# A change to a kernel

A Trainium2 kernel in Tile. Each change is traced through the code before it is run; then its result is given, and at the end why.

## The inputs

From the reference program:

~~~python
D_MODEL = 2048
BATCH = 1
SEQ = 256
DEPTH = 1
HEAD_DIM = 128
N_HEADS = D_MODEL // HEAD_DIM
N_HEADS_SB = N_HEADS // 2
N_HEADS_DIL = N_HEADS - N_HEADS_SB
D_SB = N_HEADS_SB * HEAD_DIM
D_DIL = N_HEADS_DIL * HEAD_DIM
QKV_WIDTH = 3 * (D_SB + D_DIL)
DILATED_BRANCHES = ((128, 1), (512, 4), (2048, 16))
QUERY_BLOCK = 128
D_FF = 5504
CONV_WIDTH = 3
ROPE_THETA = 10000.0
RMS_EPS = 1e-6
kernel_name = 'hybrid_stickbreaking_dilated_convffn_layer'
_drawn_inputs = setup_inputs
def setup_inputs(seed: int = 0) -> dict:
    key = jax.random.key(seed)
    ks = jax.random.split(key, 16)
    f32 = jnp.float32
    def gain(k, n):
        return 1.0 + 0.05 * jax.random.normal(k, (DEPTH, n), f32)
    return {
        'x': jax.random.normal(ks[0], (BATCH, SEQ, D_MODEL), f32),
        'pre_mix_gain': gain(ks[1], D_MODEL),
        'post_mix_gain': gain(ks[2], D_MODEL),
        'pre_ffn_gain': gain(ks[3], D_MODEL),
        'post_ffn_gain': gain(ks[4], D_MODEL),
        'w_in': jax.random.normal(ks[5], (DEPTH, D_MODEL, QKV_WIDTH), f32) * D_MODEL ** -0.5,
        'sb_out_gain': gain(ks[6], D_SB),
        'dil_out_gain': gain(ks[7], D_DIL),
        'w_out': jax.random.normal(ks[8], (DEPTH, D_SB + D_DIL, D_MODEL), f32) * (D_SB + D_DIL) ** -0.5,
        'w_up': jax.random.normal(ks[9], (DEPTH, D_MODEL, 2 * D_FF), f32) * D_MODEL ** -0.5,
        'conv_w': jax.random.normal(ks[10], (DEPTH, CONV_WIDTH, 2 * D_FF), f32) * CONV_WIDTH ** -0.5,
        'conv_b': 0.02 * jax.random.normal(ks[11], (DEPTH, 2 * D_FF), f32),
        'w_down': jax.random.normal(ks[12], (DEPTH, D_FF, D_MODEL), f32) * D_FF ** -0.5,
    }
def setup_inputs(seed=0):
    import zlib
    import numpy as np
    out = dict(_drawn_inputs(seed))
    spreads = {}
    factors = {'conv_b': 3.435}
    for name, (base, spread) in spreads.items():
        noise = np.random.default_rng([zlib.crc32(name.encode()), seed]).standard_normal(out[name].shape)
        drawn = base * np.exp(spread * noise) if base else spread * noise
        out[name] = __import__('jax').numpy.asarray(drawn.astype(out[name].dtype))
    for name, factor in factors.items():
        out[name] = (out[name] * factor).astype(out[name].dtype)
    return out
~~~

## The kernel

This version passes the check below.

~~~python
from contextlib import ExitStack
import numpy as np
import concourse.bass as bass
import concourse.tile as tile
from concourse import mybir
from concourse._compat import with_exitstack
F32 = mybir.dt.float32
F32R = mybir.dt.float32r
BF16 = mybir.dt.bfloat16
AF = mybir.ActivationFunctionType
ALU = mybir.AluOpType
PSUM = bass.MemoryType.PSUM
P = 128
D = 2048
S = 256
KT = D // P
NH = 16
DFF = 5504
FT = DFF // P
EPS = 1e-6
RAW_BUFS = 5
SCALE = 128.0 ** -0.5
NEG = -1e30
C_ID, C_TRI, C_LNC, C_COS, C_SIN, C_MSK, C_END = 0, 128, 256, 640, 896, 1152, 1280
P_PRE, P_HEAD, P_FFN, P_CW, P_CB, P_END = 0, 16, 32, 48, 48 + 258, 48 + 258 + 86
@with_exitstack
def layer_kernel(ctx: ExitStack, tc: tile.TileContext, a, out: bass.AP):
    nc = tc.nc
    V, A, T, G = nc.vector, nc.scalar, nc.tensor, nc.gpsimd
    cpool = ctx.enter_context(tc.tile_pool(name="cpool", bufs=1))
    wpool = ctx.enter_context(tc.tile_pool(name="wpool", bufs=3))
    small = ctx.enter_context(tc.tile_pool(name="small", bufs=4))
    ps_mm = ctx.enter_context(tc.tile_pool(name="ps_mm", bufs=4, space=PSUM))
    ps_at = ctx.enter_context(tc.tile_pool(name="ps_at", bufs=4, space=PSUM))
    HALF = 1024
    def load(src, w):
        raws = []
        for lo in range(0, w, HALF):
            n = min(HALF, w - lo)
            raw = wpool.tile([P, n], F32, tag="raw", name="raw", bufs=RAW_BUFS, padded_shape=[P, HALF])
            nc.sync.dma_start(raw, src[:, lo:lo + n])
            raws.append(raw)
        return raws
    def split(raws):
        parts = []
        for raw in raws:
            n = raw.shape[1]
            wh = wpool.tile([P, n], F32R, tag="wh", name="wh", bufs=4, padded_shape=[P, HALF])
            wl = wpool.tile([P, n], F32R, tag="wl", name="wl", bufs=4, padded_shape=[P, HALF])
            A.copy(wh, raw)
            V.tensor_tensor(wl, raw, wh.bitcast(F32), op=ALU.subtract)
            parts.append((wh, wl))
        return parts
    def mm_stationary(ps, parts, hi, lo):
        for i, (wh, wl) in enumerate(parts):
            for j in range(8):
                k = 8 * i + j
                ws = wh[:, j * P:(j + 1) * P]
                T.matmul(ps, ws, hi[:, k, :], start=(k == 0), stop=False)
                T.matmul(ps, ws, lo[:, k, :], start=False, stop=False)
            for j in range(8):
                k = 8 * i + j
                T.matmul(ps, wl[:, j * P:(j + 1) * P], hi[:, k, :], start=False, stop=(k == KT - 1))
    def mm_moving(ps, parts, hi, lo, k0, first, last):
        for i, (wh, wl) in enumerate(parts):
            n = wh.shape[1] // 512
            for t in range(2):
                ts = slice(t * P, (t + 1) * P)
                for j in range(n):
                    k = k0 + 2 * i + j
                    ws = wh[:, j * 512:(j + 1) * 512]
                    T.matmul(ps[t], hi[:, k, ts], ws, start=(first and i == 0 and j == 0), stop=False)
                    T.matmul(ps[t], lo[:, k, ts], ws, start=False, stop=False)
                for j in range(n):
                    k = k0 + 2 * i + j
                    T.matmul(ps[t], hi[:, k, ts], wl[:, j * 512:(j + 1) * 512], start=False,
                             stop=(last and i == len(parts) - 1 and j == n - 1))
    def rstd_of(v, n):
        l = small.tile([P, n], F32, tag=f"rl{n}", name="rl")
        A.activation(l, v, AF.Ln)
        r0 = small.tile([P, n], F32, tag=f"r0{n}", name="r0")
        A.activation(r0, l, AF.Exp, scale=-0.5)
        q = small.tile([P, n], F32, tag=f"rq{n}", name="rq")
        V.tensor_tensor(q, r0, r0, op=ALU.mult)
        V.tensor_tensor(q, q, v, op=ALU.mult)
        V.tensor_scalar(q, q, -0.5, 1.5, op0=ALU.mult, op1=ALU.add)
        r = small.tile([P, n], F32, tag=f"rr{n}", name="rr")
        V.tensor_tensor(r, r0, q, op=ALU.mult)
        return r
    chunks = []
    for g in range(4):
        for kq in range(4):
            chunks.append(("v", g, kq, a["w_v"][g, kq], 2048))
        for h in range(4 * g, 4 * g + 4):
            for s in range(2):
                chunks.append(("qk", h, s, a["w_qk"][h, s], 2048))
    for c0, c1 in ((0, 1), (2, 3)):
        for c, kqs in ((c0, (0, 1, 2)), (c1, (0, 1, 2)), (c0, (3,)), (c1, (3,))) if c0 == 0 else ((2, (0, 1, 2, 3)), (3, (0, 1, 2, 3))):
            for kq in kqs:
                chunks.append(("out", c, kq, a["w_o"][c, kq], 2048))
    for j in range(FT):
        for s in range(2):
            chunks.append(("up", j, s, a["w_up"][j, s], 2048))
    NDK = (FT + 3) // 4
    for c in range(4):
        for kq in range(NDK):
            n = min(4, FT - 4 * kq)
            chunks.append(("down", c, kq, a["w_dn"][c, :, kq * 2048:kq * 2048 + n * 512], n * 512))
    raws, parts_of = {}, {}
    LOADS, SPLITS = 2, 1
    def ahead(i):
        while len(raws) < min(len(chunks), i + 1 + LOADS):
            j = len(raws)
            raws[j] = load(chunks[j][3], chunks[j][4])
        while len(parts_of) < min(len(chunks), i + 1 + SPLITS):
            j = len(parts_of)
            parts_of[j] = split(raws[j])
        return parts_of[i]
    par = cpool.tile([P, P_END], F32, name="par")
    A.dma_start(par, a["par"])
    cst = cpool.tile([P, C_END], F32, name="cst")
    x1 = cpool.tile([P, 2, D], F32, name="x1")
    hT = [cpool.tile([P, KT, S], F32R, tag=f"hT{i}", name=f"hT{i}") for i in range(2)]
    ident = cst[:, C_ID:C_ID + P]
    phA = tc.tile_pool(name="phA", bufs=2)
    apool = phA.__enter__()
    mix = [apool.tile([P, NH, S], F32R, name=f"mix{i}", bufs=1) for i in range(2)]
    mg = apool.tile([P, 2, D], F32, name="mg", bufs=1)
    gbc = apool.tile([P, D], F32, name="gbc", bufs=1)
    raws[0] = None
    for p4 in range(4):
        xt = wpool.tile([P, 4, S], F32, tag="raw", name="xt", bufs=RAW_BUFS)
        nc.sync.dma_start(xt, a["xT"][:, p4 * 4 * S:(p4 + 1) * 4 * S].rearrange("p (k s) -> p k s", k=4))
        if p4 == 0:
            raws[0] = load(chunks[0][3], chunks[0][4])
        for j in range(4):
            k = 4 * p4 + j
            gp = par[:, P_PRE + k:P_PRE + k + 1]
            A.activation(hT[0][:, k, :], xt[:, j, :], AF.Copy, scale=gp)
            V.scalar_tensor_tensor(hT[1][:, k, :], xt[:, j, :], gp, hT[0][:, k, :].bitcast(F32), op0=ALU.mult, op1=ALU.subtract)
    A.dma_start(cst, a["cst"])
    A.dma_start(x1, a["x"].rearrange("(t p) d -> p t d", p=P))
    negones = cpool.tile([P, P], F32, name="negones")
    G.memset(negones, -1.0)
    ones = cpool.tile([P, P], F32, name="ones")
    G.memset(ones, 1.0)
    idb = cpool.tile([P, P], BF16, name="idb")
    mskb = cpool.tile([P, P], BF16, name="mskb")
    G.tensor_copy(idb, ident)
    G.tensor_copy(mskb, cst[:, C_MSK:C_MSK + P])
    ss = small.tile([P, 2], F32, tag="ssx", name="ssx", bufs=1)
    for t in range(2):
        A.activation(mg[:, t, :], x1[:, t, :], AF.Square, accum_out=ss[:, t:t + 1])
    v0 = small.tile([P, 2], F32, tag="vx", name="vx", bufs=1)
    V.tensor_scalar(v0, ss, 1.0 / D, EPS, op0=ALU.mult, op1=ALU.add)
    r0_ = rstd_of(v0, 2)
    rstd1 = cpool.tile([P, 2], F32, name="rstd1")
    V.tensor_copy(rstd1, r0_)
    def along_rows(r, name):
        ps = ps_at.tile([P, S], F32, tag="at", name=name)
        for t in range(2):
            dg = small.tile([P, P], F32, tag="diag", name="diag", bufs=1)
            V.tensor_scalar(dg, ident, r[:, t:t + 1], None, op0=ALU.mult)
            T.matmul(ps[:, t * P:(t + 1) * P], ones, dg, start=True, stop=True)
        return ps
    rB = apool.tile([P, 2, S], F32, name="rB", bufs=1)
    rps = along_rows(rstd1, "rps")
    V.tensor_scalar(rB[:, 0, :], rps, SCALE, None, op0=ALU.mult)
    V.tensor_copy(rB[:, 1, :], rps)
    cosR = apool.tile([P, 2, S], F32, name="cosR", bufs=1)
    sinR = apool.tile([P, 2, S], F32, name="sinR", bufs=1)
    for s in range(2):
        V.tensor_tensor(cosR[:, s, :], cst[:, C_COS:C_COS + S], rB[:, s, :], op=ALU.mult)
        V.tensor_tensor(sinR[:, s, :], cst[:, C_SIN:C_SIN + S], rB[:, s, :], op=ALU.mult)
    vts = {}
    def finish_head(h, at, den):
        vt = vts[h // 4]
        hc = slice((h % 4) * P, (h % 4 + 1) * P)
        po = ps_at.tile([P, 2, P], F32, tag="at", name="po")
        T.matmul(po[:, 0, :], at[:, 0:P], vt[:, 0, hc], start=True, stop=True)
        T.matmul(po[:, 1, :], at[:, P:2 * P], vt[:, 0, hc], start=True, stop=False)
        T.matmul(po[:, 1, :], at[:, 2 * P:3 * P], vt[:, 1, hc], start=False, stop=True)
        hs = small.tile([P, 2], F32, tag="hs", name="hs")
        for t in range(2):
            jk = apool.tile([P, P], F32, tag="jk", name="jk")
            A.activation(jk, po[:, t, :], AF.Square, accum_out=hs[:, t:t + 1])
        v = small.tile([P, 2], F32, tag="hv", name="hv")
        if den is None:
            V.tensor_scalar(v, hs, 1.0 / P, EPS, op0=ALU.mult, op1=ALU.add)
        else:
            e2 = small.tile([P, 2], F32, tag="e2", name="e2")
            V.scalar_tensor_tensor(e2, den, EPS, den, op0=ALU.mult, op1=ALU.mult)
            V.scalar_tensor_tensor(v, hs, 1.0 / P, e2, op0=ALU.mult, op1=ALU.add)
        r = rstd_of(v, 2)
        on = apool.tile([P, 2, P], F32, tag="on", name="on")
        for t in range(2):
            V.tensor_scalar(on[:, t, :], po[:, t, :], r[:, t:t + 1], None, op0=ALU.mult)
        yield
        pt = ps_at.tile([P, S], F32, tag="at", name="pt")
        for t in range(2):
            T.transpose(pt[:, t * P:(t + 1) * P], on[:, t, :], ident)
        gp = par[:, P_HEAD + h:P_HEAD + h + 1]
        A.activation(mix[0][:, h, :], pt, AF.Copy, scale=gp)
        V.scalar_tensor_tensor(mix[1][:, h, :], pt, gp, mix[0][:, h, :].bitcast(F32), op0=ALU.mult, op1=ALU.subtract)
    def stick_head(h, ps):
        qk = apool.tile([P, 2, S], F32, tag="qk", name="qk", bufs=3)
        V.tensor_tensor(qk, ps, rB, op=ALU.mult)
        yield
        z = ps_at.tile([P, 3 * P], F32, tag="at", name="z")
        T.matmul(z[:, 0:S], qk[:, 1, 0:P], qk[:, 0, :], start=True, stop=False, skip_group_check=True)
        T.matmul(z[:, S:3 * P], qk[:, 1, P:S], qk[:, 0, P:S], start=False, stop=False, skip_group_check=True)
        T.matmul(z[:, 0:P], idb, mskb, start=False, stop=False, skip_group_check=True)
        T.matmul(z[:, S:3 * P], idb, mskb, start=False, stop=True, skip_group_check=True)
        e = apool.tile([P, 3 * P], F32, tag="t15", name="e", bufs=3)
        A.activation(e, z, AF.Abs)
        A.activation(e, e, AF.Exp, scale=-1.0)
        A.activation(e, e, AF.Ln, bias=1.0)
        sp = apool.tile([P, 3 * P], F32, tag="t15", name="sp", bufs=3)
        V.scalar_tensor_tensor(sp, z, 0.0, e, op0=ALU.max, op1=ALU.add)
        yield
        T.matmul(z, cst[:, C_TRI:C_TRI + P], sp, start=False, stop=False, skip_group_check=True)
        T.matmul(z[:, P:S], negones, sp[:, S:3 * P], start=False, stop=True, skip_group_check=True)
        at = apool.tile([P, 3 * P], F32, tag="atw", name="atw", bufs=3)
        A.activation(at, z, AF.Exp)
        yield
        yield from finish_head(h, at, None)
    def dilated_head(h, ps):
        rot = apool.tile([P, 2, S], F32, tag="t2", name="rot", bufs=3)
        A.copy(rot[0:64], ps[64:128])
        A.copy(rot[64:128], ps[0:64])
        qk = apool.tile([P, 2, S], F32, tag="qk", name="qk", bufs=3)
        V.tensor_tensor(qk, ps, cosR, op=ALU.mult)
        V.tensor_tensor(rot, rot, sinR, op=ALU.mult)
        V.tensor_tensor(qk, qk, rot, op=ALU.add)
        yield
        z = ps_at.tile([P, 3 * P], F32, tag="at", name="z")
        T.matmul(z[:, 0:P], qk[:, 0, 0:P], qk[:, 1, 0:P], start=True, stop=True)
        T.matmul(z[:, P:3 * P], qk[:, 0, P:S], qk[:, 1, :], start=True, stop=True)
        sm = apool.tile([P, 3 * P], F32, tag="t15", name="sm", bufs=3)
        m = small.tile([P, 2], F32, tag="m", name="m")
        den = small.tile([P, 2], F32, tag="den", name="den")
        for t, cs in ((0, slice(0, P)), (1, slice(P, 3 * P))):
            V.tensor_tensor_reduce(sm[:, cs], z[:, cs], cst[:, C_LNC + cs.start:C_LNC + cs.stop], scale=1.0, scalar=NEG,
                                   op0=ALU.add, op1=ALU.max, accum_out=m[:, t:t + 1])
        V.tensor_scalar(m, m, -1.0, None, op0=ALU.mult)
        for t, cs in ((0, slice(0, P)), (1, slice(P, 3 * P))):
            A.activation(sm[:, cs], sm[:, cs], AF.Exp, bias=m[:, t:t + 1], accum_out=den[:, t:t + 1])
        yield
        pt = ps_at.tile([P, 3 * P], F32, tag="at", name="ptw")
        for i in range(3):
            T.transpose(pt[:, i * P:(i + 1) * P], sm[:, i * P:(i + 1) * P], ident)
        at = apool.tile([P, 3 * P], F32, tag="atw", name="atw", bufs=3)
        A.copy(at, pt)
        yield
        yield from finish_head(h, at, den)
    class Rows:
        def __init__(self, dst, name):
            self.dst = dst
            self.ss = small.tile([P, 2, 4], F32, tag="ss" + name, name="ss" + name, bufs=1)
        def take(self, ps, t, c):
            cs = slice(c * 512, (c + 1) * 512)
            V.tensor_tensor(self.dst[:, t, cs], ps, gbc[:, cs], op=ALU.mult)
            jk = wpool.tile([P, 512], BF16, tag="jks", name="jks", bufs=1)
            A.activation(jk, ps, AF.Square, accum_out=self.ss[:, t, c:c + 1])
        def rstd(self):
            v = small.tile([P, 2], F32, tag="rv", name="rv")
            for t in range(2):
                jk = small.tile([P, 4], F32, tag="rj", name="rj")
                V.tensor_scalar(jk, self.ss[:, t, :], 1.0 / D, EPS, op0=ALU.mult, op1=ALU.add, accum_out=v[:, t:t + 1])
            return rstd_of(v, 2)
    active = []
    def step():
        for gen in list(active):
            if next(gen, "end") == "end":
                active.remove(gen)
    mm = {}
    rows = None
    up_u = {}
    r2B = None
    yt = None
    phB = None
    conv = None
    for i, (kind, p, s, _, w) in enumerate(chunks):
        parts = ahead(i)
        if kind == "v":
            if s == 0:
                mm["v"] = [ps_mm.tile([P, 512], F32, tag="mm", name="mmv") for _ in range(2)]
            mm_moving(mm["v"], parts, hT[0], hT[1], 4 * s, s == 0, s == 3)
            if s == 3:
                vts[p] = apool.tile([P, 2, 512], F32, tag="vt", name="vt")
                for t in range(2):
                    A.activation(vts[p][:, t, :], mm["v"][t], AF.Copy, scale=rstd1[:, t:t + 1])
        elif kind == "qk":
            if s == 0:
                mm["qk"] = ps_mm.tile([P, 2, S], F32, tag="mm", name="mmqk")
            mm_stationary(mm["qk"][:, s, :], parts, hT[0], hT[1])
            if s == 1:
                active.append(stick_head(p, mm["qk"]) if p < 8 else dilated_head(p, mm["qk"]))
        elif kind == "out":
            if s == 0:
                mm["out", p] = [ps_mm.tile([P, 512], F32, tag="mm", name="mmo") for _ in range(2)]
                if rows is None:
                    nc.sync.dma_start(gbc, a["gpost"][0:1, :].partition_broadcast(P))
                    rows = Rows(mg, "o")
            mm_moving(mm["out", p], parts, mix[0], mix[1], 4 * s, s == 0, s == 3)
            if s == 3:
                for t in range(2):
                    rows.take(mm["out", p][t], t, p)
            if p == 3 and s == 3:
                r = rows.rstd()
                for c in range(4):
                    cs = slice(c * 512, (c + 1) * 512)
                    for t in range(2):
                        V.scalar_tensor_tensor(x1[:, t, cs], mg[:, t, cs], r[:, t:t + 1], x1[:, t, cs], op0=ALU.mult, op1=ALU.add)
                    for b in range(2):
                        pt = ps_at.tile([P, 2, S], F32, tag="at", name="pth")
                        for j in range(2):
                            k = 4 * c + 2 * b + j
                            for t in range(2):
                                T.transpose(pt[:, j, t * P:(t + 1) * P], x1[:, t, k * P:(k + 1) * P], ident)
                        for j in range(2):
                            k = 4 * c + 2 * b + j
                            gp = par[:, P_FFN + k:P_FFN + k + 1]
                            A.activation(hT[0][:, k, :], pt[:, j, :], AF.Copy, scale=gp)
                            V.scalar_tensor_tensor(hT[1][:, k, :], pt[:, j, :], gp, hT[0][:, k, :].bitcast(F32),
                                                   op0=ALU.mult, op1=ALU.subtract)
                ss2 = small.tile([P, 2], F32, tag="ssx", name="ss2", bufs=1)
                for t in range(2):
                    A.activation(mg[:, t, :], x1[:, t, :], AF.Square, accum_out=ss2[:, t:t + 1])
                v2 = small.tile([P, 2], F32, tag="vx", name="v2", bufs=1)
                V.tensor_scalar(v2, ss2, 1.0 / D, EPS, op0=ALU.mult, op1=ALU.add)
                r2 = rstd_of(v2, 2)
                r2B = cpool.tile([P, S], F32, name="r2B")
                V.tensor_copy(r2B, along_rows(r2, "r2ps"))
                phA.__exit__(None, None, None)
                phB = ctx.enter_context(tc.tile_pool(name="phB", bufs=2))
                yt = [phB.tile([P, FT, S], F32R, name=f"yt{i}", bufs=1) for i in range(2)]
        elif kind == "up":
            ps = ps_mm.tile([P, S], F32, tag="mm", name="mmu")
            mm_stationary(ps, parts, hT[0], hT[1])
            f = FT * s + p
            cw = lambda n: par[:, P_CW + 3 * f + n:P_CW + 3 * f + n + 1]
            u = phB.tile([P, S], F32, tag="u", name="u")
            V.tensor_tensor(u, ps, r2B, op=ALU.mult)
            cv = phB.tile([P, S], F32, tag=f"cv{s}", name="cv")
            A.activation(cv, u, AF.Identity, scale=cw(2), bias=par[:, P_CB + f:P_CB + f + 1])
            V.scalar_tensor_tensor(cv[:, 1:], u[:, :S - 1], cw(1), cv[:, 1:], op0=ALU.mult, op1=ALU.add)
            V.scalar_tensor_tensor(cv[:, 2:], u[:, :S - 2], cw(0), cv[:, 2:], op0=ALU.mult, op1=ALU.add)
            if s == 0:
                A.activation(cv, cv, AF.Gelu_apprx_tanh)
                conv = cv
            else:
                V.tensor_tensor(cv, conv, cv, op=ALU.mult)
                A.copy(yt[0][:, p, :], cv)
                V.tensor_tensor(yt[1][:, p, :], cv, yt[0][:, p, :].bitcast(F32), op=ALU.subtract)
        else:
            if s == 0:
                mm["dn"] = [ps_mm.tile([P, 512], F32, tag="mm", name="mmd") for _ in range(2)]
                if p == 0:
                    gbc = cpool.tile([P, D], F32, tag="hT1", name="gbc2", padded_shape=[P, KT * S])
                    nc.sync.dma_start(gbc, a["gpost"][1:2, :].partition_broadcast(P))
                    fg = cpool.tile([P, 2, D], F32, tag="hT0", name="fg")
                    rows = Rows(fg, "d")
            mm_moving(mm["dn"], parts, yt[0], yt[1], 4 * s, s == 0, s == NDK - 1)
            if s == NDK - 1:
                for t in range(2):
                    rows.take(mm["dn"][t], t, p)
                if p == 3:
                    r = rows.rstd()
                    for c in range(4):
                        cs = slice(c * 512, (c + 1) * 512)
                        for t in range(2):
                            V.scalar_tensor_tensor(fg[:, t, cs], fg[:, t, cs], r[:, t:t + 1], x1[:, t, cs], op0=ALU.mult, op1=ALU.add)
                            nc.sync.dma_start(out[t * P:(t + 1) * P, cs], fg[:, t, cs])
        step()
def _constants():
    f32 = np.float32
    c = np.zeros((P, C_END), f32)
    i = np.arange(P)
    c[:, C_ID:C_ID + P] = np.eye(P, dtype=f32)
    c[:, C_TRI:C_TRI + P] = np.where(i[:, None] >= i[None, :], f32(-1), f32(0))
    q, k = np.arange(S)[:, None], np.arange(S)[None, :]
    d = q - k
    n = np.zeros((S, S), np.int64)
    for window, dil in ((128, 1), (512, 4), (2048, 16)):
        n += (d >= 0) & (d % dil == 0) & (d // dil <= window // dil)
    ln = np.where(n > 0, np.log(np.maximum(n, 1)), NEG).astype(f32)
    c[:, C_LNC:C_LNC + P] = ln[:P, :P]
    c[:, C_LNC + P:C_LNC + 3 * P] = ln[P:, :]
    inv = f32(10000.0) ** (-np.arange(0, P, 2, dtype=f32) / f32(P))
    ang = np.arange(S, dtype=f32)[None, :] * inv[:, None].astype(f32)
    c[:, C_COS:C_COS + S] = np.concatenate([np.cos(ang), np.cos(ang)], 0)
    c[:, C_SIN:C_SIN + S] = np.concatenate([-np.sin(ang), np.sin(ang)], 0)
    c[:, C_MSK:C_MSK + P] = np.where(i[:, None] >= i[None, :], f32(NEG), f32(0))
    return c
def _laid_out(inp):
    x = np.asarray(inp["x"])[0]
    w_in = np.asarray(inp["w_in"])[0]
    blk = w_in.reshape(KT, P, 48, P).transpose(2, 1, 0, 3)
    q = np.concatenate([blk[0:8], blk[24:32]], 0)
    k = np.concatenate([blk[8:16], blk[32:40]], 0)
    wv = w_in.reshape(4, 4, P, 12, 512).transpose(3, 0, 2, 1, 4)
    cols = lambda v, n: np.asarray(v).reshape(n, P).T
    heads = np.concatenate([np.asarray(inp["sb_out_gain"])[0], np.asarray(inp["dil_out_gain"])[0]])
    par = np.concatenate([
        cols(inp["pre_mix_gain"], KT), cols(heads, NH), cols(inp["pre_ffn_gain"], KT),
        np.asarray(inp["conv_w"])[0].reshape(3, 2 * FT, P).transpose(2, 1, 0).reshape(P, 6 * FT),
        cols(inp["conv_b"], 2 * FT)], 1)
    arrays = {
        "x": x,
        "xT": x.T.reshape(KT, P, S).transpose(1, 0, 2).reshape(P, KT * S),
        "w_qk": np.stack([q, k], 1).reshape(NH, 2, P, 2048),
        "w_v": np.concatenate([wv[4:6], wv[10:12]], 0).reshape(4, 4, P, 2048),
        "w_o": np.asarray(inp["w_out"])[0].reshape(4, 4, P, 4, 512).transpose(3, 0, 2, 1, 4).reshape(4, 4, P, 2048),
        "w_up": np.asarray(inp["w_up"])[0].reshape(KT, P, 2, FT, P).transpose(3, 2, 1, 0, 4).reshape(FT, 2, P, 2048),
        "w_dn": np.asarray(inp["w_down"])[0].reshape(FT, P, 4, 512).transpose(2, 1, 0, 3).reshape(4, P, FT * 512),
        "par": par,
        "gpost": np.concatenate([np.asarray(inp["post_mix_gain"]), np.asarray(inp["post_ffn_gain"])], 0),
        "cst": _constants(),
    }
    return {n: np.ascontiguousarray(v) for n, v in arrays.items()}
def kernel(**inputs):
    import concourse.bacc as bacc
    from concourse.bass_utils import run_bass_kernel_spmd
    nc = bacc.Bacc("TRN2", target_bir_lowering=False, num_devices=1)
    arrays = _laid_out(inputs)
    aps = {n: nc.dram_tensor(f"in_{n}", v.shape, F32, kind="ExternalInput").ap() for n, v in arrays.items()}
    out = nc.dram_tensor("out_0", (S, D), F32, kind="ExternalOutput").ap()
    with tile.TileContext(nc) as tc:
        layer_kernel(tc, aps, out)
    r = run_bass_kernel_spmd(nc, [{f"in_{n}": v for n, v in arrays.items()}], core_ids=[0])
    return np.asarray(r.results[0]["out_0"]).reshape(1, S, D)
~~~

## The check

Each version is built for the chip and then run in the instruction-level simulator with its race detector on. The run must end, and the outputs must be finite and agree with the reference within bounds. A version can fail by a data race, a semaphore race, a deadlock, NaN or inf, wrong values, a read of memory that it has not written, or a refusal by the build. The simulator fills memory that was never written with NaN and refuses most reads of bytes that still belong to an earlier tile. Tile gives a tile its slot at its first write; tiles of one tag take their slots in the order in which the code first writes them, while other ready work may be reordered; a deadlock over slots is found when the kernel is built.

## Change 1, to the kernel above

~~~diff
--- before.py
+++ after.py
@@ -33,10 +33,10 @@
     ps_mm = ctx.enter_context(tc.tile_pool(name="ps_mm", bufs=4, space=PSUM))
     ps_at = ctx.enter_context(tc.tile_pool(name="ps_at", bufs=4, space=PSUM))
     HALF = 1024
-    def load(src, w):
+    def load(src, w, piece=HALF):
         raws = []
-        for lo in range(0, w, HALF):
-            n = min(HALF, w - lo)
+        for lo in range(0, w, piece):
+            n = min(piece, w - lo)
             raw = wpool.tile([P, n], F32, tag="raw", name="raw", bufs=RAW_BUFS, padded_shape=[P, HALF])
             nc.sync.dma_start(raw, src[:, lo:lo + n])
             raws.append(raw)
@@ -62,19 +62,21 @@
                 k = 8 * i + j
                 T.matmul(ps, wl[:, j * P:(j + 1) * P], hi[:, k, :], start=False, stop=(k == KT - 1))
     def mm_moving(ps, parts, hi, lo, k0, first, last):
+        k1 = k0
         for i, (wh, wl) in enumerate(parts):
             n = wh.shape[1] // 512
             for t in range(2):
                 ts = slice(t * P, (t + 1) * P)
                 for j in range(n):
-                    k = k0 + 2 * i + j
+                    k = k1 + j
                     ws = wh[:, j * 512:(j + 1) * 512]
                     T.matmul(ps[t], hi[:, k, ts], ws, start=(first and i == 0 and j == 0), stop=False)
                     T.matmul(ps[t], lo[:, k, ts], ws, start=False, stop=False)
                 for j in range(n):
-                    k = k0 + 2 * i + j
+                    k = k1 + j
                     T.matmul(ps[t], hi[:, k, ts], wl[:, j * 512:(j + 1) * 512], start=False,
                              stop=(last and i == len(parts) - 1 and j == n - 1))
+            k1 += n
     def rstd_of(v, n):
         l = small.tile([P, n], F32, tag=f"rl{n}", name="rl")
         A.activation(l, v, AF.Ln)
@@ -106,18 +108,22 @@
         for kq in range(NDK):
             n = min(4, FT - 4 * kq)
             chunks.append(("down", c, kq, a["w_dn"][c, :, kq * 2048:kq * 2048 + n * 512], n * 512))
-    raws, parts_of = {}, {}
+    raws, parts_of, between = {}, {}, {}
     LOADS, SPLITS = 2, 1
     def ahead(i):
         while len(raws) < min(len(chunks), i + 1 + LOADS):
             j = len(raws)
+            if j in between:
+                nc.sync.dma_start(*between[j])
             raws[j] = load(chunks[j][3], chunks[j][4])
         while len(parts_of) < min(len(chunks), i + 1 + SPLITS):
             j = len(parts_of)
             parts_of[j] = split(raws[j])
         return parts_of[i]
+    A.preload_act_table_set("natural_log_exp_and_others")
+    gpre = cpool.tile([P, KT], F32, name="gpre")
+    A.dma_start(gpre, a["par"][:, P_PRE:P_PRE + KT])
     par = cpool.tile([P, P_END], F32, name="par")
-    A.dma_start(par, a["par"])
     cst = cpool.tile([P, C_END], F32, name="cst")
     x1 = cpool.tile([P, 2, D], F32, name="x1")
     hT = [cpool.tile([P, KT, S], F32R, tag=f"hT{i}", name=f"hT{i}") for i in range(2)]
@@ -127,35 +133,40 @@
     mix = [apool.tile([P, NH, S], F32R, name=f"mix{i}", bufs=1) for i in range(2)]
     mg = apool.tile([P, 2, D], F32, name="mg", bufs=1)
     gbc = apool.tile([P, D], F32, name="gbc", bufs=1)
-    raws[0] = None
-    for p4 in range(4):
-        xt = wpool.tile([P, 4, S], F32, tag="raw", name="xt", bufs=RAW_BUFS)
-        nc.sync.dma_start(xt, a["xT"][:, p4 * 4 * S:(p4 + 1) * 4 * S].rearrange("p (k s) -> p k s", k=4))
-        if p4 == 0:
-            raws[0] = load(chunks[0][3], chunks[0][4])
-        for j in range(4):
-            k = 4 * p4 + j
-            gp = par[:, P_PRE + k:P_PRE + k + 1]
-            A.activation(hT[0][:, k, :], xt[:, j, :], AF.Copy, scale=gp)
-            V.scalar_tensor_tensor(hT[1][:, k, :], xt[:, j, :], gp, hT[0][:, k, :].bitcast(F32), op0=ALU.mult, op1=ALU.subtract)
-    A.dma_start(cst, a["cst"])
-    A.dma_start(x1, a["x"].rearrange("(t p) d -> p t d", p=P))
+    xt = mg.rearrange("p t d -> p (t d)").rearrange("p (k s) -> p k s", k=KT)
+    def load_x(lo, hi):
+        nc.sync.dma_start(xt[:, lo:hi, :], a["xT"][:, lo * S:hi * S].rearrange("p (k s) -> p k s", k=hi - lo))
+    def split_x(lo, hi):
+        for k in range(lo, hi):
+            gp = gpre[:, k:k + 1]
+            A.activation(hT[0][:, k, :], xt[:, k, :], AF.Copy, scale=gp)
+            V.scalar_tensor_tensor(hT[1][:, k, :], xt[:, k, :], gp, hT[0][:, k, :].bitcast(F32), op0=ALU.mult, op1=ALU.subtract)
+    raws[0], parts_of[0] = [], []
+    for k in range(4):
+        load_x(k, k + 1)
+        raws[0] += load(chunks[0][3][:, k * 512:(k + 1) * 512], 512)
+        split_x(k, k + 1)
+        parts_of[0] += split(raws[0][k:k + 1])
+    for i in range(1, 4):
+        load_x(4 * i, 4 * i + 4)
+        raws[i] = load(chunks[i][3], chunks[i][4])
+        split_x(4 * i, 4 * i + 4)
+        if i == 1:
+            parts_of[1] = split(raws[1])
+    between[4] = (x1[:, 0, :], a["x"][0:P, :])
+    between[5] = (x1[:, 1, :], a["x"][P:S, :])
+    between[6] = (cst, a["cst"])
+    between[7] = (par, a["par"])
     negones = cpool.tile([P, P], F32, name="negones")
     G.memset(negones, -1.0)
     ones = cpool.tile([P, P], F32, name="ones")
     G.memset(ones, 1.0)
     idb = cpool.tile([P, P], BF16, name="idb")
     mskb = cpool.tile([P, P], BF16, name="mskb")
-    G.tensor_copy(idb, ident)
-    G.tensor_copy(mskb, cst[:, C_MSK:C_MSK + P])
-    ss = small.tile([P, 2], F32, tag="ssx", name="ssx", bufs=1)
-    for t in range(2):
-        A.activation(mg[:, t, :], x1[:, t, :], AF.Square, accum_out=ss[:, t:t + 1])
-    v0 = small.tile([P, 2], F32, tag="vx", name="vx", bufs=1)
-    V.tensor_scalar(v0, ss, 1.0 / D, EPS, op0=ALU.mult, op1=ALU.add)
-    r0_ = rstd_of(v0, 2)
+    rB = apool.tile([P, 2, S], F32, name="rB", bufs=1)
+    cosR = apool.tile([P, 2, S], F32, name="cosR", bufs=1)
+    sinR = apool.tile([P, 2, S], F32, name="sinR", bufs=1)
     rstd1 = cpool.tile([P, 2], F32, name="rstd1")
-    V.tensor_copy(rstd1, r0_)
     def along_rows(r, name):
         ps = ps_at.tile([P, S], F32, tag="at", name=name)
         for t in range(2):
@@ -163,15 +174,21 @@
             V.tensor_scalar(dg, ident, r[:, t:t + 1], None, op0=ALU.mult)
             T.matmul(ps[:, t * P:(t + 1) * P], ones, dg, start=True, stop=True)
         return ps
-    rB = apool.tile([P, 2, S], F32, name="rB", bufs=1)
-    rps = along_rows(rstd1, "rps")
-    V.tensor_scalar(rB[:, 0, :], rps, SCALE, None, op0=ALU.mult)
-    V.tensor_copy(rB[:, 1, :], rps)
-    cosR = apool.tile([P, 2, S], F32, name="cosR", bufs=1)
-    sinR = apool.tile([P, 2, S], F32, name="sinR", bufs=1)
-    for s in range(2):
-        V.tensor_tensor(cosR[:, s, :], cst[:, C_COS:C_COS + S], rB[:, s, :], op=ALU.mult)
-        V.tensor_tensor(sinR[:, s, :], cst[:, C_SIN:C_SIN + S], rB[:, s, :], op=ALU.mult)
+    def first_norm():
+        G.tensor_copy(idb, ident)
+        G.tensor_copy(mskb, cst[:, C_MSK:C_MSK + P])
+        ss = small.tile([P, 2], F32, tag="ssx", name="ssx", bufs=1)
+        for t in range(2):
+            A.activation(gbc, x1[:, t, :], AF.Square, accum_out=ss[:, t:t + 1])
+        v0 = small.tile([P, 2], F32, tag="vx", name="vx", bufs=1)
+        V.tensor_scalar(v0, ss, 1.0 / D, EPS, op0=ALU.mult, op1=ALU.add)
+        V.tensor_copy(rstd1, rstd_of(v0, 2))
+        rps = along_rows(rstd1, "rps")
+        V.tensor_scalar(rB[:, 0, :], rps, SCALE, None, op0=ALU.mult)
+        V.tensor_copy(rB[:, 1, :], rps)
+        for s in range(2):
+            V.tensor_tensor(cosR[:, s, :], cst[:, C_COS:C_COS + S], rB[:, s, :], op=ALU.mult)
+            V.tensor_tensor(sinR[:, s, :], cst[:, C_SIN:C_SIN + S], rB[:, s, :], op=ALU.mult)
     vts = {}
     def finish_head(h, at, den):
         vt = vts[h // 4]
@@ -280,6 +297,8 @@
     yt = None
     phB = None
     conv = None
+    late = None
+    LATE = 3
     for i, (kind, p, s, _, w) in enumerate(chunks):
         parts = ahead(i)
         if kind == "v":
@@ -287,9 +306,20 @@
                 mm["v"] = [ps_mm.tile([P, 512], F32, tag="mm", name="mmv") for _ in range(2)]
             mm_moving(mm["v"], parts, hT[0], hT[1], 4 * s, s == 0, s == 3)
             if s == 3:
-                vts[p] = apool.tile([P, 2, 512], F32, tag="vt", name="vt")
+                late = LATE if p == 0 else 0
+        if kind in ("v", "qk") and late is not None:
+            if late == 0:
+                g = p // 4 if kind == "qk" else p
+                if g == 0:
+                    first_norm()
+                vts[g] = apool.tile([P, 2, 512], F32, tag="vt", name="vt")
                 for t in range(2):
-                    A.activation(vts[p][:, t, :], mm["v"][t], AF.Copy, scale=rstd1[:, t:t + 1])
+                    A.activation(vts[g][:, t, :], mm["v"][t], AF.Copy, scale=rstd1[:, t:t + 1])
+                late = None
+            else:
+                late -= 1
+        if kind == "v":
+            pass
         elif kind == "qk":
             if s == 0:
                 mm["qk"] = ps_mm.tile([P, 2, S], F32, tag="mm", name="mmqk")
~~~

### Trace

1. Hunks in order.
 - `load` gains `piece`; tag `raw`, tiles padded to 4 KiB, 5 slots.
 - `mm_moving` replaces `k0 + 2*i + j` by a running `k1`.
 - `ahead` may issue a `between[j]` DMA on `nc.sync`.
 - `preload_act_table_set` and `gpre` [128,16] are added; the early `par` DMA goes.
 - The `xt` ring tiles become a view of `mg`; chunk 0 loads in four 512-wide pieces; the DMAs of `x1`, `cst` and `par` move to `between[4..7]`.
 - The norm, `rB`, `cosR`, `sinR`, `idb` and `mskb` writes move into `first_norm()`, with `gbc` as the Square junk output.
 - A counter `late`, starting at `LATE = 3`, decides when `first_norm()` and the `vt` evacuation are issued.

2. `mm_moving`. Old full chunk: two parts, n = 2, k = k0..k0+3. New: k1 advances by n, giving the same values. Chunk 0 now has four parts with n = 1: k = 0, 1, 2, 3. `start` is set only for i = 0, j = 0, for each `ps[t]`, each in its own bank. The last down chunk has n = 3 blocks: parts of 1024 and 512, k = 40, 41, then 42. Indices hold.

3. `raw` slots. Chunk 0 takes tiles 1–4, chunk 1 takes 5–6, chunk 2 takes 7–8, chunk 3 takes 9–10. Tile 6 needs tile 1, freed by `split(raws[0][0:1])`, already written. Tile 10 needs tile 5, freed by the split of chunk 1.

4. `wh`/`wl`, 4 slots each. Chunk 0 fills all four. `split(raws[1])` is written in the prologue, before the matmuls that read chunk 0's parts. Is that a cycle? Those matmuls need `hT` k = 0..3 and chunk 0's parts, all produced by earlier code, and two free `mm` banks. Nothing they need waits on chunk 1's split, and other ready work may be issued ahead of a blocked first write. Chunk 0's matmuls then free slots 1 and 2. No cycle. Tile 10 of `raw` resolves after that too.

5. `xt` is a view of `mg`: 16*256 = 4096 floats, equal to 2*2048. `load_x(lo,hi)` writes exactly the k range that `split_x` reads. `mg` is next written by `Rows.take` in the out phase, the same tile, so the overlap is tracked. `gpre` is filled by its DMA before the first `gpre[:, k:k+1]`.

6. Space. cpool: 1568+5120+16384+32768+512+512+256+256+8+1024 = 58408, plus 64 for `gpre` = 58472. wpool: 20480+16384+16384+1024 = 54272. phA: 32768+16384+8192+6144+1024+2048+6144+4608+4608+6144+8192 = 96256. Sum 209000. small: nominally near 1 KiB; with every tile rounded to at least 32 bytes, 15 four-slot-or-single tags plus `diag` come to about 2048. Total near 211072, against about 212,800. It fits, and the growth is 64 bytes.

7. Moved DMAs. `ahead(i)` loads up to chunk i+2; the prologue has four. `ahead(2)` loads chunk 4 after `x1[:,0,:]`; `ahead(3)` chunk 5 after `x1[:,1,:]`; `ahead(4)` issues `cst`; `ahead(5)` issues `par`. So `x1` and `cst` are written in code order by i = 4, and `par` by i = 5. First `par` read is `finish_head`, later. These close.

8. When does `first_norm()` run? Chunks 0–3 are `("v",0,0..3)`, chunk 4 is `("qk",0,0)`, chunk 5 is `("qk",0,1)`, chunk 6 is `("qk",1,0)`.
 - i = 3: `late = LATE if p == 0 else 0` gives 3; the block below runs in the same trip, `late -= 1` gives 2.
 - i = 4: 2 becomes 1.
 - i = 5: 1 becomes 0; `first_norm()` is not called.
 - i = 6: `late == 0`, `first_norm()` is called.

9. Who reads its products first? At i = 5, s == 1 executes `active.append(stick_head(p, mm["qk"]) ...)`. The trip ends with `step()`, inside the loop, which does `next(gen)` on every active generator. The new generator runs to its first `yield`, issuing `V.tensor_tensor(qk, ps, rB, op=ALU.mult)`. That is at i = 5, one trip before `V.tensor_scalar(rB[:, 0, :], rps, SCALE, ...)` at i = 6.

10. Does anything write `rB` earlier? The declaration `rB = apool.tile(...)` only names it, and a tile has its slot from its first write. The removed lines were the sole early writers; the only writers left are in `first_norm()`. Tile derives dependencies from code order, so the i = 6 write would be ordered after the i = 5 read, not before it. No scheduling freedom repairs this.

11. Remaining consumers. Head 0's second stage (`idb`, `mskb`) runs at the `step()` of i = 6, after `first_norm()`. `vts[0]` is set at i = 6 and used by `finish_head` several trips later. For g = 1, `late` is 0 at once and `vts[1]` follows in the same trip. `gbc` as junk precedes its later DMA, in code order. Whether `preload_act_table_set` accepts this name is not shown by the code, and the Trainium skill names the set but no such call.

12. Forecast: the certain fault is the read of `rB` at i = 5 before any write; it is met on every schedule. It would show as a read of unwritten memory, at the build or in the simulator. NaN in head 0's `qk` is the next form it could take, since unwritten bytes hold NaN; a build refusal is a lesser possibility.

Verdict before the run: it reads memory that it has not written, or goes out of bounds (chance of passing: 4 in 100).

### Result

The version read memory that it had not written, or went out of bounds.

~~~text
RuntimeError: Attempt to read data for sbuf tensor rB_174 (id: 42) accessed memory that's uninitialized
~~~

## Trying a fix

Steps 8 to 10 found this fault: the message's `rB_174` is the tile `rB`, which head 0 reads at i = 5, while `LATE = 3` holds `first_norm()` back to i = 6. The call must come by i = 5, after the `cst` load at i = 4.

~~~diff
--- before.py
+++ after.py
@@ -299,5 +299,5 @@
     conv = None
     late = None
-    LATE = 3
+    LATE = 2
     for i, (kind, p, s, _, w) in enumerate(chunks):
         parts = ahead(i)
~~~

With `LATE = 2`, `late` is 1 after i = 3 and 0 after i = 4, so `first_norm()` runs at i = 5 before `active.append` and `step()`. The loads of `x1` and `cst` stand earlier, at i = 2 to 4. Banks and space do not grow: the two `mmv` tiles are released one trip sooner. What remains is a second fault hidden behind the first, in the moved loads or the view of `mg`, which looks unlikely. Chance of passing: 91 in 100.

The patched version passed the check.

The run confirms that the patched version passes the check; it was not run on a chip. The patch cures the fault: the writes of `rB` now come before the read of head 0 in code order, and no extra ordering is added. It gives up one trip of the deferral, so the norm is issued one chunk earlier. The moved loads and the view of `mg` passed only together with the rest; no run tested them alone.

## Why change 1 failed

The deciding rule is that a read must follow a write in code order, since Tile takes its dependencies from that order. The need for a write comes from the check's terms, the order from the code. Before the change, `rB` was written in the prologue, ahead of the chunk loop, so every head came after it.

A chip would be harmed too, by the code's order: head 0 would scale its queries and keys by whatever bytes that memory held (not run).

The trace in hindsight. The forecast was right, and steps 8, 9 and 10 decided it. The counts of steps 2, 3, 6 and 7 hold on recount.

One loose statement is in step 11: `finish_head` "several trips later". In the failing version head 0 advances in trips 5, 6 and 7 and enters `finish_head` in trip 8, two trips after `vts[0]` is set.

The result took step 12's first form. The run reached a read of uninitialized memory, so the build did not refuse `preload_act_table_set`, which step 11 left open; the patched version keeps that call and passes.

To carry over. When setup code is deferred behind a loop countdown, run the counter trip by trip, including a decrement in the trip that sets it, and compare the firing trip with the first generator step that reads the deferred tiles.
